# A change to a kernel

A Trainium2 kernel in Tile for eight cores. Each change is traced through the code before it is run; then its result is given, and at the end why.

## The inputs

From the reference program:

~~~python
D_MODEL = 1024
BATCH = 1
SEQ = 512
DEPTH = 1
ATTN_HEADS = 8
ATTN_HEAD_DIM = 64
ATTN_V_DIM = 2 * ATTN_HEAD_DIM
Q_BLOCK = 128
NUM_BUCKETS = 32
MAX_DISTANCE = 128
SSM_EXPAND = 2
SSM_D_INNER = SSM_EXPAND * D_MODEL
SSM_HEAD_DIM = 64
SSM_HEADS = SSM_D_INNER // SSM_HEAD_DIM
SSM_GROUPS = 4
SSM_HEADS_PER_GROUP = SSM_HEADS // SSM_GROUPS
SSM_STATE = 128
SSM_CONV = 4
SSM_CHUNK = 128
D_FF = 2816
FFN_CONV = 3
RMS_EPS = 1e-6
SUBLN_EPS = 1e-5
Q_COLS = ATTN_HEADS * 2 * ATTN_HEAD_DIM
K_COLS = ATTN_HEADS * 2 * ATTN_HEAD_DIM
V_COLS = ATTN_HEADS * ATTN_V_DIM
Z_COLS = SSM_D_INNER
BC_COLS = SSM_GROUPS * SSM_STATE
XBC_COLS = SSM_D_INNER + 2 * BC_COLS
DT_COLS = SSM_HEADS
GATE_COLS = 2 * D_MODEL
IN_COLS = Q_COLS + K_COLS + V_COLS + Z_COLS + XBC_COLS + DT_COLS + GATE_COLS
kernel_name = "hybrid_diffattn_mamba2_gated_convffn"
~~~

The reference program's inputs, by name, type and shape, before any split over the cores:

~~~text
x: bfloat16 [1, 512, 1024]
rel_bias: bfloat16 [32, 8]
norm_mix_g: bfloat16 [1, 1024]
w_in: bfloat16 [1, 1024, 10272]
q_norm_g: bfloat16 [1, 64]
k_norm_g: bfloat16 [1, 64]
lambda_q1: bfloat16 [1, 64]
lambda_k1: bfloat16 [1, 64]
lambda_q2: bfloat16 [1, 64]
lambda_k2: bfloat16 [1, 64]
attn_subln_g: bfloat16 [1, 128]
conv_ssm_w: bfloat16 [1, 4, 3072]
conv_ssm_b: bfloat16 [1, 3072]
dt_bias: bfloat16 [1, 32]
a_log: bfloat16 [1, 32]
d_skip: bfloat16 [1, 32]
ssm_norm_g: bfloat16 [1, 2048]
w_proj_attn: bfloat16 [1, 1024, 1024]
w_proj_ssm: bfloat16 [1, 2048, 1024]
w_out: bfloat16 [1, 1024, 1024]
norm_ffn_g: bfloat16 [1, 1024]
w_up: bfloat16 [1, 1024, 5632]
conv_ffn_w: bfloat16 [1, 3, 5632]
conv_ffn_b: bfloat16 [1, 5632]
w_down: bfloat16 [1, 2816, 1024]
~~~

## The kernel

This version passes the check below. Parts that the changes do not touch are left out, as marked.

~~~python
import ml_dtypes
import numpy as np
import concourse.bass as bass
from concourse import mybir
BF = mybir.dt.bfloat16
FH = mybir.dt.float16
F32 = mybir.dt.float32
A = mybir.ActivationFunctionType
OP = mybir.AluOpType
AX = mybir.AxisListType
ET = mybir.EngineType
GR = [list(range(8))]
def input_shard_spec():
    return {}
def _bucket(n):
    n = np.maximum(n, 0)
    nf = np.maximum(n, 1).astype(np.float32)
    large = 16 + (np.log(nf / np.float32(16)) / np.float32(np.log(128 / 16)) * np.float32(16)).astype(np.int32)
    return np.where(n < 16, n, np.minimum(large, 31))
def _consts():
    p = np.arange(128)
    eye = np.eye(128)
# ... lines 23 to 42 left out
def kernel(tc, ins, outs):
# ... lines 44 to 50 left out
    V, S, G, T, D = nc.vector, nc.scalar, nc.gpsimd, nc.tensor, nc.sync
    with tc.sbuf_pool(name="sb", bufs=1) as sb, tc.psum_pool(name="ps", bufs=6) as pp, \
            tc.tile_pool(name="dr", bufs=1, space=bass.MemoryType.DRAM) as dp, \
            tc.manual_schedule(engines={ET.PE, ET.Activation, ET.DVE, ET.SP}):
        TAGS = {}
        for tag, n, names in (
            ("t8a", 1, "hT oall"), ("dg4", 1, "dcw dfw"), ("wpa", 1, "wpa wdm0"), ("wpsA", 1, "wpsA wdm1"), ("wpsB", 1, "wpsB wdm2"),
            ("wxs", 1, "wxs everyA"), ("wz", 1, "wz everyB"),
            ("f2", 3, "qr kr orr acc am cf cfB cfC"), ("pad", 4, "padxs0 padxs1 padB padC up0 up1 up2 up3 up4 up5"),
            ("s1", 5, "qsq ksq osq ysq0 ysq1 dec0 dec1 dec2 dec3 yos0 yos1 sg0 sg1 sg2 cc0 cc1"),
            ("at", 4, "at0 at1 at2 at3 gT0 gT1 gT2"), ("u0", 1, "xw"), ("u1", 1, "wvd x1"), ("u2", 1, "mix qn"), ("u3", 1, "mxT kn"), ("u4", 1, "h2 cvB"),
# ... lines 62 to 66 left out
        def st(shape, dt, name):
            if name in TAGS:
                return sb.tile(shape, dt, name=name, tag=TAGS[name][0], bufs=TAGS[name][1])
            return sb.tile(shape, dt, name=name)
        def ps(dt=F32, n=512):
            return pp.tile([128, n], dt, name="bank", tag="bank")
        def psl(n=512):
            return pp.tile([128, n], F32, name="bankL", tag="bankL", bufs=2)
        def mm(o, l, r, start, stop):
            T.matmul(o, l, r, start=start, stop=stop, skip_group_check=True)
        wtile = st([128, 512], BF, "wtile")
        V.memset(wtile[:], 0.0)
        def warm(n):
            p_ = ps()
            for _ in range(n):
                mm(p_[:], wtile[:, 0:128], wtile[:], True, True)
        xt = st([128, 4, 1024], BF, "xt")
        ident = st([128, 128], FH, "ident")
        cbf = st([128, 3, 128], BF, "cbf")
        pk0 = st([8, 128], BF, "pk0")
        D.dma_start(out=xt[:, 0, :], in_=ins["x"][0, 0:128, :])
        S.dma_start(out=xt[:, 1, :], in_=ins["x"][0, 128:256, :])
        D.dma_start(out=xt[:, 2, :], in_=ins["x"][0, 256:384, :])
        S.dma_start(out=xt[:, 3, :], in_=ins["x"][0, 384:512, :])
        S.preload_act_table_set("natural_log_exp_and_others")
        D.dma_start(out=ident[:], in_=idd[:, :])
        D.dma_start(out=cbf[:], in_=cbfd[:, :].rearrange("p (a b) -> p a b", a=3))
        D.dma_start(out=pk0[:], in_=ins["norm_mix_g"][0].rearrange("(k p) -> k p", p=128))
        identb, trib, lowb = [cbf[:, i, :] for i in range(3)]
        oht = st([33, 384], FH, "oht")
        D.dma_start(out=oht[:], in_=ohd[:, :])
        relc = st([33, 1], BF, "relc")
        V.memset(relc[32:33, :], 1.0)
        D.dma_start(out=relc[0:32, :], in_=ins["rel_bias"][:, bass.ds(pid, 1)])
# ... lines 101 to 124 left out
        G.dma_start(out=dsk[:], in_=ins["d_skip"][0, bass.ds(pidg * 4, 4)].partition_broadcast(128))
        pf = st([4, 2, 352], BF, "pf")
        G.dma_start(out=pf[0:3, :, :], in_=ins["conv_ffn_w"][0].rearrange("t (h c) -> t h c", h=2)[:, :, bass.ds(pidg * 352, 352)])
        G.dma_start(out=pf[3:4, :, :], in_=ins["conv_ffn_b"].rearrange("t (h c) -> t h c", h=2)[:, :, bass.ds(pidg * 352, 352)])
        eps6 = st([128, 1], F32, "eps6")
        eps5 = st([128, 1], F32, "eps5")
# ... lines 131 to 149 left out
        def x_stats():
            for t2 in range(2):
                tt = slice(2 * t2, 2 * t2 + 2)
                for t in (2 * t2, 2 * t2 + 1):
                    S.activation(junk[:], xt[:, t, 0:512], A.Square, accum_out=ssx[:, 0, t:t + 1])
                    V.scalar_tensor_tensor(junk2[:], xt[:, t, 512:1024], 1.0, xt[:, t, 512:1024], OP.mult, OP.mult,
                                           accum_out=ssx[:, 1, t:t + 1])
                V.tensor_tensor(ssx[:, 0, tt], ssx[:, 0, tt], ssx[:, 1, tt], OP.add)
                S.activation(rstd[:, tt], ssx[:, 0, tt], A.Ln, scale=1.0 / 1024, bias=eps6[:])
                S.activation(rstd[:, tt], rstd[:, tt], A.Exp, scale=-0.5)
            for t in range(4):
                V.tensor_scalar(diag[:, t, :], ident[:], rstd[:, t:t + 1], None, OP.mult)
        win = ins["w_in"][0]
        def wload(name, c0, n, tile=None, sl=None, np_=2):
            t_ = tile if tile is not None else st([128, 8, n], BF, name)
            dst = t_[:] if sl is None else t_[:, :, sl[0]:sl[1]]
            kn_ = 8 // np_
            for kh in range(np_):
                D.dma_start(out=dst[:, kh * kn_:kh * kn_ + kn_, :], in_=win[kh * kn_ * 128:(kh + 1) * kn_ * 128, c0].rearrange("(k p) c -> p k c", p=128))
            return t_
# ... lines 170 to 173 left out
        wload("wdt", bass.ds(pid * 4 + 8192, 4), 4, wvd, (128, 132), np_=1)
        warm(8)
        g0p = psl(n=8)
        mm(g0p[:, 0:8], pk0[:], identb[0:8, 0:8], True, True)
        g0 = st([128, 8], F32, "g0")
        fp = psl(n=384)
        mm(fp[:, 0:384], relc[:].to_broadcast([33, 128]), oht[:], True, True)
        fv = st([128, 384], FH, "fv")
        x_stats()
        V.tensor_copy(g0[:], g0p[:])
        V.tensor_copy(fv[:], fp[:, 0:384])
        fdr = dp.tile([128, 384], FH, name="fdr")
        D.dma_start(out=fdr[:, :], in_=fv[:])
# ... lines 187 to 190 left out
        D.dma_start(out=tb[:], in_=fdr[:, :].flatten()[127:127 + 128 * 383].rearrange("(q w) -> q w", w=383)[:, 0:256])
        wz = wload("wz", bass.ds(pid * 256 + 3072, 256), 256)
        wg = st([128, 8, 2, 128], BF, "wg")
        for q in range(2):
            D.dma_start(out=wg[:, :, q, :], in_=win[:, bass.ds(pid * 128 + 8224 + q * 1024, 128)].rearrange("(k p) c -> p k c", p=128))
        sel16 = st([128, 2, 2, 128], FH, "sel16")
        D.dma_start(out=sel16[:], in_=s16d[:, :].rearrange("p (a b c) -> p a b c", a=2, b=2))
        sel32 = st([128, 2, 128], F32, "sel32")
        D.dma_start(out=sel32[:], in_=s32d[:, :].rearrange("p (a b) -> p a b", a=2))
        wpa = st([128, 8, 1024], BF, "wpa")
        wpad = ins["w_proj_attn"][0].rearrange("(k p) c -> p k c", p=128)
        for i in range(4):
            D.dma_start(out=wpa[:, 2 * i:2 * i + 2, :], in_=wpad[:, 2 * i:2 * i + 2, :])
        wps = [st([128, 8, 1024], BF, "wps" + c) for c in "AB"]
        wpsd = ins["w_proj_ssm"][0].rearrange("(k p) c -> p k c", p=128)
        for i in range(8):
            D.dma_start(out=wps[i // 4][:, 2 * (i % 4):2 * (i % 4) + 2, :], in_=wpsd[:, 2 * i:2 * i + 2, :])
        xr = st([128, 2, 256], BF, "xr")
        gfB = st([128, 256], BF, "gfB")
        for q4 in range(4):
            D.dma_start(out=xr[q4 * 32:q4 * 32 + 32],
                        in_=ins["x"][0, bass.ds(pid * 64, 64), q4 * 256:(q4 + 1) * 256].rearrange("(h t) c -> t h c", h=2))
            D.dma_start(out=gfB[q4 * 32:q4 * 32 + 32, :],
                        in_=ins["norm_ffn_g"][0, q4 * 256:(q4 + 1) * 256].partition_broadcast(32))
        wod = ins["w_out"][0].rearrange("(j r q c) n -> r j c q n", j=2, r=4, q=4)
        wo = st([128, 2, 4, 1024], BF, "wo")
        MW = (128, 128, 96)
        wu = st([128, 8, 704], BF, "wu")
        scr = dp.tile([4, 2], BF, name="scr")
        wdv = ins["w_down"][0].rearrange("(r c) n -> c r n", c=352)
        wdm = []
        def load_wo(r):
            for j in range(2):
                D.dma_start(out=wo[r * 32:r * 32 + 32, j, :, :], in_=wod[r, j])
        for r in range(3):
            load_wo(r)
        def load_wu(hf, kh):
            D.dma_start(out=wu[:, 4 * kh:4 * kh + 4, hf * 352:(hf + 1) * 352],
                        in_=ins["w_up"][0][512 * kh:512 * kh + 512, bass.ds(pid * 352 + hf * 2816, 352)].rearrange("(k p) c -> p k c", p=128))
        def load_wd(m, rs=(0, 2, 4, 6)):
            if len(wdm) == m:
                wdm.append(st([128, 8, 1024], BF, "wdm%d" % m))
            for r in rs:
                D.dma_start(out=wdm[m][0:MW[m], r:r + 2, :], in_=wdv[m * 128:m * 128 + MW[m], r:r + 2, :])
        hT = st([128, 8, 512], FH, "hT")
        hp = [ps() for k in range(6)]
        for t in range(4):
            for k in range(6):
                mm(hp[k][:, t * 128:(t + 1) * 128], xt[:, t, k * 128:(k + 1) * 128], diag[:, t, :], True, True)
        for k in range(8):
            if k < 6:
                p_ = hp[k]
            else:
                p_ = ps()
                for t in range(4):
                    mm(p_[:, t * 128:(t + 1) * 128], xt[:, t, k * 128:(k + 1) * 128], diag[:, t, :], True, True)
            if k % 2 == 0:
                S.activation(hT[:, k, :], p_[:], A.Copy, scale=g0[:, k:k + 1])
            else:
                V.tensor_scalar(hT[:, k, :], p_[:], g0[:, k:k + 1], None, OP.mult)
        def proj_into(p_, w, c0):
            for k in range(8):
                mm(p_[:], w[:, k, c0:c0 + 128], hT[:, k, :], k == 0, k == 7)
            return p_
        def projT(w, c0):
            return proj_into(ps(), w, c0)
        qp = projT(wq, 0)
        qsq = st([128, 512], BF, "qsq")
        S.activation(qsq[:], qp[:], A.Square)
        pcp = psl(n=32)
        for m in range(4):
            mm(pcp[:, m * 8:m * 8 + 8], pk[:, m, :], identb[0:8, 0:8], True, True)
        pc = st([128, 4, 8], F32, "pc")
        V.tensor_copy(pc[:].rearrange("p a b -> p (a b)"), pcp[:, 0:32])
        gq8 = st([128, 1], F32, "gq8")
        V.tensor_scalar(gq8[:], pc[:, 0, 6:7], 0.125, None, OP.mult)
        gsub = st([128, 1], F32, "gsub")
        V.tensor_scalar(gsub[:], pc[:, 2, 5:6], 0.8, None, OP.mult)
        kp = projT(wk, 0)
        ksq = st([128, 512], BF, "ksq")
        S.activation(ksq[:], kp[:], A.Square)
        def qk_norm(nm, p_, sq, gcol):
            s_ = ps()
            mm(s_[:], blkb[:], sq[:], True, True)
            r_ = st([128, 512], F32, nm + "r")
            S.activation(r_[:], s_[:], A.Ln, bias=eps6[:])
            S.activation(r_[:], r_[:], A.Exp, scale=-0.5)
            o_ = st([128, 512], FH, nm + "n")
            V.scalar_tensor_tensor(o_[:], p_[:], gcol, r_[:], OP.mult, OP.mult)
            return o_
        vrow = st([128, 4, 128], FH, "vrow")
        dtr = st([128, 4, 4], F32, "dtr")
        def v_part(t2):
            p_ = ps(n=264)
            for tt in range(2):
                t = t2 * 2 + tt
                for k in range(8):
                    mm(p_[:, tt * 132:tt * 132 + 132], hT[:, k, t * 128:(t + 1) * 128], wvd[:, k, :], k == 0, k == 7)
            pv = p_[:].rearrange("p (t c) -> p t c", t=2)
            V.tensor_tensor(dtr[:, 2 * t2:2 * t2 + 2, :], pv[:, :, 128:132], dtb[:].unsqueeze(1).to_broadcast([128, 2, 4]), OP.add)
            return pv
        vp0 = v_part(0)
# ... lines 293 to 302 left out
        S.activation(dta[:], dta[:], A.Exp)
        S.activation(dta[:], dta[:], A.Ln, bias=1.0)
        dt = st([128, 16], F32, "dt")
        V.scalar_tensor_tensor(dt[:], dtrf, 0.0, dta[:], OP.max, OP.add)
        adt = st([128, 4, 4], F32, "adt")
        V.scalar_tensor_tensor(adt[:], dt[:].rearrange("p (c h) -> p c h", c=4), -1.0,
# ... lines 309 to 311 left out
        for h in range(4):
            for c in range(4):
                G.tensor_scalar(wall[:, h, c, :], trib, adtf[:, c * 4 + h:c * 4 + h + 1], None, OP.mult)
        xpad, xc, cf = {}, {}, {}
        def pad_evac(nm, p_, on_act):
            xp = st([128, 516], BF, "pad" + nm)
            G.memset(xp[:, 0:4], 0.0)
            if on_act:
                S.activation(xp[:, 4:516], p_[:], A.Copy)
            else:
                V.tensor_copy(xp[:, 4:516], p_[:])
            xpad[nm] = xp
        def conv_head(m, nm, p_):
            pad_evac(nm, p_, True)
            f_ = st([128, 512], F32, "cf" + nm)
            S.activation(f_[:], p_[:], A.Identity, scale=pc[:, m, 3:4], bias=pc[:, m, 4:5])
            cf[nm] = f_
        def conv_taps(m, nm):
            f_ = cf[nm]
            for tap in range(3):
                V.scalar_tensor_tensor(f_[:], xpad[nm][:, 1 + tap:513 + tap], pc[:, m, tap:tap + 1], f_[:], OP.mult, OP.add)
        dcw = st([128, 8, 128], BF, "dcw")
        def conv_diag(m):
            for i in range(4 * m, 4 * m + 4):
                V.tensor_scalar(dcw[:, i, :], identb, pc[:, i // 4, i % 4:i % 4 + 1], None, OP.mult)
        dgd = st([128, 2, 128], BF, "dgd")
        dcol = st([128, 2], F32, "dcol")
        for hh in range(2):
            G.tensor_copy(dcol[hh * 64:hh * 64 + 64, :], dsk[hh * 64:hh * 64 + 64, hh:4:2])
        for j in range(2):
            G.tensor_scalar(dgd[:, j, :], identb, dcol[:, j:j + 1], None, OP.mult)
        Pm, rr, sms, mxs = {}, {}, {}, {}
        def scores_mm(i):
            w_ = (i + 1) * 128
            b0 = max(w_ - 256, 0)
            sp = []
            for m in range(2):
                s_ = ps()
                mm(s_[:, 0:w_], qn[64 * m:64 * m + 64, i * 128:(i + 1) * 128], kn[64 * m:64 * m + 64, 0:w_], True, False)
                mm(s_[:, b0:w_], ident[:], tb[:, 256 - (w_ - b0):256], False, True)
                sp.append(s_)
            return sp
        def softmax(i, sp):
            w_ = (i + 1) * 128
            sms[i] = st([128, 2], F32, "sm%d" % i)
            mxs[i] = st([128, 2], F32, "mx%d" % i)
            Pm[i] = []
            for m in range(2):
                V.tensor_reduce(mxs[i][:, m:m + 1], sp[m][:, 0:w_], AX.X, OP.max, negate=True)
                p_ = st([128, w_], FH, "P%d%d" % (i, m))
                S.activation(p_[:], sp[m][:, 0:w_], A.Exp, bias=mxs[i][:, m:m + 1], accum_out=sms[i][:, m:m + 1])
                Pm[i].append(p_)
        def softdiag(i):
            r_ = st([128, 2], F32, "rs%d" % i)
            V.reciprocal(r_[:], sms[i][:])
            V.tensor_tensor(r_[:, 1:2], r_[:, 1:2], nlam[:], OP.mult)
            dg = st([128, 2, 128], FH, "dg%d" % i)
            for m in range(2):
                V.tensor_scalar(dg[:, m, :], ident[:], r_[:, m:m + 1], None, OP.mult)
            rr[i] = dg
        dec, E_ = [], []
        def seg_dec(h):
            s_ = ps()
            mm(s_[:], lowb, wall[:, h].rearrange("p c t -> p (c t)"), True, True)
            d_ = st([128, 512], BF, "dec%d" % h)
            S.activation(d_[:], s_[:], A.Exp)
            dec.append(d_)
        zs, zg, ats, atp = {}, {}, {}, {}
        def conv_mm(m, nm):
            c_ = ps()
            for tap in range(4):
                mm(c_[:], dcw[:, 4 * m + tap, :], xpad[nm][:, 1 + tap:513 + tap], tap == 0, tap == 3)
            return c_
        def conv_act(m, nm, c_):
            o_ = st([128, 512], BF, "cv" + nm)
            if c_ is None:
                S.activation(o_[:], cf[nm][:], A.Silu)
            else:
                S.activation(o_[:], c_[:], A.Silu, bias=pc[:, m, 4:5])
            xc[nm] = o_
        def att_a(i):
            atp[i] = ps()
            for j in range(i + 1):
                sl = slice(j * 128, (j + 1) * 128)
                mm(atp[i][:, sl], Pm[i][0][:, sl], rr[i][:, 0, :], True, False)
                mm(atp[i][:, sl], Pm[i][1][:, sl], rr[i][:, 1, :], False, True)
        def att_evac(i, on_act=False):
            at = st([128, 512], FH, "at%d" % i)
            (S.copy if on_act else V.tensor_copy)(at[:, 0:(i + 1) * 128], atp[i][:, 0:(i + 1) * 128])
            ats[i] = at
        def att_o(i):
            for j in range(i + 1):
                mm(oT[:, i * 128:(i + 1) * 128], vrow[:, j, :], ats[i][:, j * 128:(j + 1) * 128], j == 0, j == i)
        def z_act(j):
            zs[j] = st([128, 512], BF, "zs%d" % j)
            S.activation(zs[j][:], zp[j][:], A.Silu)
        def z_gain(j):
            zg[j] = st([128, 512], BF, "zg%d" % j)
            S.activation(zg[j][:], zs[j][:], A.Copy, scale=pc[:, j, 5:6])
# ... lines 411 to 442 left out
        V.tensor_tensor(ex[:, 0:12], ltb[:, 16:28], ltb[:, 0:12], OP.subtract)
        V.tensor_tensor(ex[:, 12:20], ex[:, 0:8], ltb[:, 20:28], OP.add)
        V.tensor_tensor(ex[:, 20:24], ex[:, 12:16], ltb[:, 24:28], OP.add)
        S.activation(ex[:], ex[:], A.Exp)
        xs1p = projT(wxs, 128)
# ... lines 448 to 456 left out
        att_a(2)
        att_evac(2, True)
        pad_evac("xs1", xs1p, False)
        seg_dec(1)
        conv_diag(0)
        zp = [proj_into(psl(), wz, 0)]
        conv_diag(1)
        oT = psl()
        seg_dec(2)
        att_a(1)
# ... lines 467 to 476 left out
        def E_mm(j):
            s_ = ps()
            for hh in range(2):
                mm(s_[hh * 64:hh * 64 + 64, :], onesb[:, 0:64], wall[:, 2 * j + hh].rearrange("p c t -> p (c t)"), True, True)
            e_ = st([128, 384], BF, "E%d" % j)
            S.activation(e_[:], s_[:, 128:512], A.Exp)
            E_.append(e_)
        E_mm(0)
        onp = ps()
        mm(onp[:], o128b[:], osq[:], True, True)
        orr = st([128, 512], F32, "orr")
        S.activation(orr[:], onp[:], A.Ln, bias=eps5[:])
        S.activation(orr[:], orr[:], A.Exp, scale=-0.5)
        E_mm(1)
        S.preload_act_table_set("silu_and_others")
        conv_taps(3, "C")
        a2o = st([128, 8, 192], BF, "a2o")
        gp = []
        def gates_mm(s8s):
            for s8 in s8s:
                if s8 % 4 == 0:
                    gp.append(ps())
                s4 = s8 % 4
                for k in range(8):
                    for q in range(2):
                        mm(gp[-1][q * 64:q * 64 + 64, s4 * 128:(s4 + 1) * 128], hT[:, k, s8 * 64:s8 * 64 + 64],
                           wg[:, k, :, q * 64:q * 64 + 64], k == 0, k == 7)
        gs = {}
        def gates_act(sh):
            gs[sh] = st([128, 512], FH, "gs%d" % sh)
            S.activation(gs[sh][:], gp[sh][:], A.Tanh, scale=0.5)
        def gates_perm(sh):
            p_ = ps()
            gv = gs[sh][:].rearrange("p (s b c) -> p b s c", b=2, c=32)
            for H in range(2):
                for b in range(2):
                    mm(p_[:, 256 * H:256 * H + 256], sel16[:, H, b], gv[:, b], b == 0, b == 1)
            o_ = g2o[:, 4 * sh:4 * sh + 4, :].rearrange("p s (h f) -> p h s f", h=2)
            i_ = p_[:].rearrange("p (h s f) -> p h s f", h=2, s=4)
            for H in range(2):
                if sh:
                    V.tensor_scalar(o_[:, H], i_[:, H], 0.5, 0.5, OP.mult, OP.add)
                else:
                    S.activation(o_[:, H], i_[:, H], A.Identity, scale=0.5, bias=half[:])
        for j in range(2):
            cx = conv_mm(j, "xs%d" % j)
            conv_act(j, "xs%d" % j, cx)
        zp.append(proj_into(ps(), wz, 128))
        conv_act(2, "B", None)
        conv_act(3, "C", None)
        BT, CT = xc["B"], xc["C"]
        xrp = pp.tile([128, 16, 64], BF, name="bank", tag="bank")
        xrf = xrp[:].rearrange("p a b -> p (a b)")
        for c in range(4):
            for j in range(2):
                T.transpose(xrf[:, c * 256 + j * 128:c * 256 + j * 128 + 128], xc["xs%d" % j][:, c * 128:(c + 1) * 128], identb)
        xrow = st([128, 8, 64], BF, "xrow")
        S.copy(xrow[:], xrp[:, 0:8, :])
        xdt = st([128, 16, 64], BF, "xdt")
        xw = st([128, 24, 64], BF, "xw")
# ... lines 537 to 545 left out
        for j in range(4):
            n = 512 - 128 * j
            c_ = ps()
            mm(c_[:, 0:n], BT[:, j * 128:(j + 1) * 128], CT[:, j * 128:512], True, True)
            V.tensor_tensor(cbd[:, j, :], c_[:, 0:128], trib, OP.mult)
            if j < 3:
                o_ = st([128, 384], BF, "cbo%d" % j)
                S.copy(o_[:, 0:n - 128], c_[:, 128:n])
                cbo.append(o_)
        gates_mm((0, 1))
        z_act(0)
        Mh = [None] * 4
        cbf_ = cbd[:].rearrange("p c t -> p (c t)")
        def m_mul(h):
            Mh[h] = st([128, 512], BF, "M%d" % h)
            (G if h == 3 else V).tensor_tensor(Mh[h][:], dec[h][:], cbf_, OP.mult)
        m_mul(3)
        m_mul(0)
# ... lines 564 to 567 left out
        slot = {(0, 1): 0, (1, 2): 1, (2, 3): 2, (0, 2): 3, (1, 3): 4, (0, 3): 5}
        yos, yd = [], []
        for j in range(2):
            yo = ps()
            for i in range(1, 4):
                for jj in range(i):
                    sl_ = slot[(jj, i)]
                    mm(yo[:, i * 128:(i + 1) * 128], xw[:, sl_ * 4 + 2 * j:sl_ * 4 + 2 * j + 2, :].rearrange("p a b -> p (a b)"),
                       cbo[jj][:, (i - jj - 1) * 128:(i - jj) * 128], jj == 0, jj == i - 1)
            yos_ = st([128, 384], BF, "yos%d" % j)
            V.tensor_tensor(yos_[:], yo[:, 128:512], E_[j][:], OP.mult)
            yos.append(yos_)
            if j == 0:
                m_mul(2)
        for j in range(2):
            d_ = psl()
            mm(d_[:], dgd[:, j, :], xc["xs%d" % j][:], True, False)
            for hh in range(2):
                for c in range(4):
                    mm(d_[hh * 64:hh * 64 + 64, c * 128:(c + 1) * 128], xdt[:, c * 4 + 2 * j + hh, :],
                       Mh[2 * j + hh][:, c * 128:(c + 1) * 128], False, False)
            mm(d_[:, 128:512], identb, yos[j][:], False, True)
            yd.append(d_)
            V.tensor_tensor(a2o[:, :, 64 + 64 * j:128 + 64 * j], d_[:].rearrange("p (s t) -> p s t", s=8),
                            zg[j][:].rearrange("p (s t) -> p s t", s=8), OP.mult)
        gates_mm((2, 3))
        gates_act(0)
        g2o = st([128, 8, 128], BF, "g2o")
        D.dma_start(out=scr[3:4, :], in_=a2o[0:1, 7, 190:192])
        load_wo(3)
        a2i = st([128, 8, 192], BF, "a2i")
        with tc.collective(replica_groups=GR, shared_outs=[a2i[:]], sems=1) as cc:
            (rv,) = cc.sems
            inc = cc.remote_dma_broadcast_einops(a2i[:], a2o[:], remote_sem=rv, rearrange="R p S f -> S p R f")
            cc.wait_inc(rv, inc, acquire=[a2i[:]])
        gates_mm((4, 5, 6, 7))
        sqs = []
        for j in range(2):
            y_ = st([128, 512], BF, "y%d" % j)
            V.tensor_tensor(y_[:], yd[j][:], zs[j][:], OP.mult)
            q_ = st([128, 512], BF, "ysq%d" % j)
            S.activation(q_[:], y_[:], A.Square)
            sqs.append(q_)
        gates_act(1)
        gates_perm(0)
        statp = psl(n=8)
        for s8 in range(8):
            for j in range(2):
                for q in range(2):
                    mm(statp[q * 64:q * 64 + 64, s8:s8 + 1], sqs[j][:, s8 * 64:s8 * 64 + 64], onesb[:, 0:1], j == 0, j == 1)
        st2o = st([128, 8, 2], BF, "st2o")
        V.tensor_copy(st2o[:, :, 0:1], statp[:, 0:8].unsqueeze(2))
        V.tensor_tensor(st2o[:, :, 1:2], statp[:, 0:8].unsqueeze(2), st2o[:, :, 0:1], OP.subtract)
        S.preload_act_table_set("natural_log_exp_and_others")
        wpsv = [w[:].rearrange("p k (r q c) -> p k q r c", r=8, q=4) for w in wps]
        wpav = wpa[:].rearrange("p k (r q c) -> p k q r c", r=8, q=4)
        r8 = lambda ap: ap.rearrange("p (r c) -> p r c", r=8)
        sst = st([128, 4], F32, "sst")
        rg = st([128, 2, 4], F32, "rg")
        acc = st([128, 2, 256], F32, "acc")
        am = st([128, 2, 256], F32, "am")
        mix = st([128, 2, 256], BF, "mix")
        mxT = st([128, 2, 2, 128], BF, "mxT")
        x1 = st([128, 2, 256], F32, "x1")
        ss1 = st([128, 2], F32, "ss1")
        r1 = st([128, 2], F32, "r1")
        h2 = st([128, 2, 256], FH, "h2")
        pat, pg, mT, wop, p2s, hTp, mine, every = {}, {}, {}, {}, {}, {}, {}, {}
        ts = [slice(0, 32), slice(32, 64)]
        def attn_mm(H):
            pat[H] = ps(n=256)
            for R in range(8):
                for q in range(4):
                    mm(pat[H][q * 32:q * 32 + 32, :], a2i[:, R, 32 * H:32 * H + 32], wpav[:, R, q], R == 0, R == 7)
        def ssm_mm(H, g):
            pg[H, g] = ps(n=256)
            for kk in range(4):
                R, j = 2 * g + kk // 2, kk % 2
                c0 = 64 + 64 * j + 32 * H
                for q in range(4):
                    mm(pg[H, g][q * 32:q * 32 + 32, :], a2i[:, R, c0:c0 + 32], wpsv[g // 2][:, 4 * (g % 2) + kk, q], kk == 0, kk == 3)
        def am_v(H):
            V.tensor_tensor(r8(am[:, H]), r8(pat[H][:]), g2v[:, H, 0], OP.mult)
        def ssm_v(H, g):
            if g == 0:
                V.tensor_scalar(acc[:, H], pg[H, g][:], rg[:, H, 0:1], None, OP.mult)
            else:
                V.scalar_tensor_tensor(acc[:, H], pg[H, g][:], rg[:, H, g:g + 1], acc[:, H], OP.mult, OP.add)
        def mix_v(H):
            V.tensor_tensor(r8(acc[:, H]), r8(acc[:, H]), g2v[:, H, 1], OP.mult)
            V.tensor_tensor(mix[:, H], am[:, H], acc[:, H], OP.add)
        def mix_T(H):
            mT[H] = pp.tile([128, 2, 128], BF, name="bank", tag="bank")
            for j in range(2):
                T.transpose(mT[H][:, j, :], mix[:, H, j * 128:(j + 1) * 128], identb)
            S.copy(mxT[:, H], mT[H][:])
        def out_mm(H):
            wop[H] = ps(n=256)
            n = 0
            for j in range(2):
                for kq in range(4):
                    for q in range(4):
                        mm(wop[H][q * 32:q * 32 + 32, :], mxT[:, H, j, kq * 32:kq * 32 + 32],
                           wo[:, j, kq, q * 256:(q + 1) * 256], n == 0, n == 7)
                    n += 1
        def x1_v(H):
            V.tensor_tensor(x1[:, H], wop[H][:], xr[:, H], OP.add)
            S.activation(junk[:, 256 * H:256 * H + 256], x1[:, H], A.Square, accum_out=ss1[:, H:H + 1])
        def nrm(H):
            p2s[H] = ps(n=2)
            mm(p2s[H][:, 0:1], pair32, ss1[:, H:H + 1], True, True)
            S.activation(r1[:, H:H + 1], p2s[H][:, 0:1], A.Ln, bias=eps6[:])
            S.activation(r1[:, H:H + 1], r1[:, H:H + 1], A.Exp, scale=-0.5)
        def h2_v(H):
            V.scalar_tensor_tensor(h2[:, H], x1[:, H], r1[:, H:H + 1], gfB[:], OP.mult, OP.mult)
        def h2_T(H):
            hTp[H] = pp.tile([128, 2, 128], FH, name="bank", tag="bank")
            for j in range(2):
                T.transpose(hTp[H][:, j, :], h2[:, H, j * 128:(j + 1) * 128], ident[:])
            mn = st([128, 4, 2, 32], FH, "mine" + "AB"[H])
            S.copy(mn[:].rearrange("p q j t -> p j q t"), hTp[H][:].rearrange("p j (q t) -> p j q t", q=4))
            mine[H] = mn
            every[H] = st([128, 8, 8, 32], FH, "every" + "AB"[H])
            with tc.collective(replica_groups=GR, shared_outs=[every[H][:]], sems=1) as cc:
                (rv,) = cc.sems
                inc = cc.remote_dma_broadcast_einops(every[H][:].rearrange("p r k t -> p r (k t)"), mn[:].rearrange("p q j t -> p (q j t)"),
                                                     remote_sem=rv, repeat="R p f -> S p R f")
                cc.wait_inc(rv, inc, acquire=[every[H][:]])
        gates_perm(1)
        attn_mm(0)
        g2i = st([128, 8, 128], BF, "g2i")
        st2i = st([128, 8, 2], BF, "st2i")
        with tc.collective(replica_groups=GR, shared_outs=[st2i[:], g2i[:]], sems=2) as cc:
            i0 = cc.remote_dma_broadcast_einops(st2i[:], st2o[:],
                                                remote_sem=cc.sems[0], rearrange="R p S f -> S p R f")
            i1 = cc.remote_dma_broadcast_einops(g2i[:], g2o[:], remote_sem=cc.sems[1], rearrange="R p S f -> S p R f")
            cc.wait_inc(cc.sems[0], i0, acquire=[st2i[:]])
            cc.wait_inc(cc.sems[1], i1, acquire=[g2i[:]])
        g2v = g2i[:].rearrange("p r (h g c) -> p h g r c", h=2, g=2)
        D.dma_start(out=scr[0:1, :], in_=g2o[0:1, 7, 126:128])
        for kh in range(2):
            for hf in range(2):
                load_wu(hf, kh)
        load_wd(0, (0, 2))
        V.tensor_reduce(sst[:], st2i[:].rearrange("p (g b) e -> p g b e", b=2), AX.XY, OP.add)
        ssm_mm(0, 0)
        rgp = psl(n=8)
        for H in range(2):
            mm(rgp[:, 4 * H:4 * H + 4], sel32[:, H], sst[:], True, True)
        rgf = rg[:].rearrange("p h g -> p (h g)")
        S.activation(rgf, rgp[:, 0:8], A.Ln, bias=eps5[:])
        S.activation(rgf, rgf, A.Exp, scale=-0.5)
        ssm_v(0, 0)
        ssm_mm(0, 1)
        ssm_v(0, 1)
        ssm_mm(0, 2)
        ssm_v(0, 2)
        am_v(0)
        ssm_mm(0, 3)
        ssm_v(0, 3)
        mix_v(0)
        attn_mm(1)
        ssm_mm(1, 0)
        ssm_v(1, 0)
        mix_T(0)
        am_v(1)
        ssm_mm(1, 1)
        ssm_v(1, 1)
        out_mm(0)
        ssm_mm(1, 2)
        x1_v(0)
        ssm_v(1, 2)
        warm(1)
        nrm(0)
        ssm_mm(1, 3)
        ssm_v(1, 3)
        h2_v(0)
        V.tensor_tensor(r8(acc[:, 1]), r8(acc[:, 1]), g2v[:, 1, 1], OP.mult)
        V.tensor_tensor(mix[:, 1], am[:, 1], acc[:, 1], OP.add)
        h2_T(0)
        D.dma_start(out=scr[1:2, :], in_=mine[0][0:1, 0, 0, 0:2].bitcast(BF))
        load_wd(0, (4,))
        mix_T(1)
        warm(2)
        out_mm(1)
        x1_v(1)
        warm(2)
        nrm(1)
        h2_v(1)
        warm(2)
        h2_T(1)
        S.preload_act_table_set("silu_and_others")
        D.dma_start(out=scr[2:3, :], in_=mine[1][0:1, 0, 0, 0:2].bitcast(BF))
        load_wd(0, (6,))
        load_wd(1)
        load_wd(2)
        pfp = psl(n=32)
        V.memset(pfp[:], 0.0)
        for r in range(6):
            m = r % 3
            mm(pfp[0:MW[m], 4 * r:4 * r + 4], pf[:, r // 3, m * 128:m * 128 + MW[m]], identb[0:4, 0:4], True, True)
        pfc = st([128, 32], F32, "pfc")
        V.tensor_copy(pfc[:], pfp[:])
        dfw = st([128, 6, 128], BF, "dfw")
        for hf in range(2):
            for tap in range(3):
                c = 4 * (3 * hf + 2) + tap
                V.tensor_scalar(dfw[:, hf * 3 + tap, :], identb, pfc[:, c:c + 1], None, OP.mult)
        gT = [st([128, 512], BF, "gT%d" % m) for m in range(3)]
        gi = [st([128, 8, 64], BF, "gi%d" % m) for m in range(3)]
        V.memset(gT[2][96:128, :], 0.0)
        def exch3(m):
            with tc.collective(replica_groups=GR, shared_outs=[gi[m][:]], sems=1) as cc:
                (rv,) = cc.sems
                inc = cc.remote_dma_broadcast_einops(gi[m][:], gT[m][:].rearrange("p (s t) -> p s t", s=8), remote_sem=rv,
                                                     rearrange="R p S f -> S p R f")
                cc.wait_inc(rv, inc, acquire=[gi[m][:]])
        sgs, ups, upp, upf = {}, {}, {}, {}
        def up_part(r, i):
            hf, m = r // 3, r % 3
            M = MW[m]
            if i == 0:
                upp[r] = ps()
            o_ = upp[r][0:M, :].rearrange("p (r h t) -> p h r t", r=8, h=2)[:, i]
            for k in range(8):
                mm(o_, wu[:, k, hf * 352 + m * 128:hf * 352 + m * 128 + M], every[i][:, :, k, :], k == 0, k == 7)
        def up_evac(r):
            M = MW[r % 3]
            up = st([128, 514], BF, "up%d" % r)
            V.memset(up[:, 0:2], 0.0)
            S.copy(up[0:M, 2:514], upp[r][0:M, :])
            ups[r] = up
            if r != 5:
                upf[r] = st([128, 512], F32, "cf")
                S.activation(upf[r][0:M, :], upp[r][0:M, :], A.Identity, scale=pfc[0:M, 4 * r + 2:4 * r + 3],
                             bias=pfc[0:M, 4 * r + 3:4 * r + 4])
        def conv_dve(r):
            hf, m = r // 3, r % 3
            M = MW[m]
            u, f_ = ups[r], upf[r]
            V.scalar_tensor_tensor(f_[0:M, :], u[0:M, 0:512], pfc[0:M, 4 * r:4 * r + 1], f_[0:M, :], OP.mult, OP.add)
            if hf == 0:
                V.scalar_tensor_tensor(f_[0:M, :], u[0:M, 1:513], pfc[0:M, 4 * r + 1:4 * r + 2], f_[0:M, :], OP.mult, OP.add)
                sg = st([128, 512], BF, "sg%d" % m)
                S.activation(sg[0:M, :], f_[0:M, :], A.Silu)
                sgs[m] = sg
            else:
                c_ = st([128, 512], BF, "cc%d" % hf)
                V.scalar_tensor_tensor(c_[0:M, :], u[0:M, 1:513], pfc[0:M, 4 * r + 1:4 * r + 2], f_[0:M, :], OP.mult, OP.add)
                V.tensor_tensor(gT[m][0:M, :], c_[0:M, :], sgs[m][0:M, :], OP.mult)
        def conv_pe(r):
            hf, m = r // 3, r % 3
            M = MW[m]
            c_ = ps()
            for tap in range(3):
                mm(c_[0:M, :], dfw[0:M, hf * 3 + tap, 0:M], ups[r][0:M, tap:tap + 512], tap == 0, tap == 2)
            if hf == 0:
                sg = st([128, 512], BF, "sg%d" % m)
                S.activation(sg[0:M, :], c_[0:M, :], A.Silu, bias=pfc[0:M, 4 * r + 3:4 * r + 4])
                sgs[m] = sg
            else:
                V.scalar_tensor_tensor(gT[m][0:M, :], c_[0:M, :], pfc[0:M, 4 * r + 3:4 * r + 4], sgs[m][0:M, :], OP.add, OP.mult)
        up_part(0, 0)
        up_part(3, 0)
        up_part(1, 0)
        up_part(4, 0)
        up_part(0, 1)
        up_evac(0)
        up_part(3, 1)
        up_evac(3)
        conv_dve(0)
        up_part(1, 1)
        up_evac(1)
        conv_dve(3)
        exch3(0)
        up_part(4, 1)
        up_evac(4)
        conv_dve(1)
        up_part(2, 0)
        up_part(2, 1)
        up_evac(2)
        conv_dve(4)
        exch3(1)
        up_part(5, 0)
        up_part(5, 1)
        up_evac(5)
        conv_dve(2)
        pd = [psl(n=256) for i in range(2)]
        def down(i, m):
            M = MW[m]
            for R in range(8):
                for q in range(4):
                    mm(pd[i][q * 32:q * 32 + 32, 0:256], gi[m][0:M, R, 32 * i:32 * i + 32], wdm[m][0:M, R, q * 256:q * 256 + 256],
                       m == 0 and R == 0, m == 2 and R == 7)
        down(0, 0)
        conv_pe(5)
        exch3(2)
        down(1, 0)
        down(0, 1)
        oall = st([128, 2, 8, 256], BF, "oall")
        ov = out[0].rearrange("(r h t) c -> h t r c", h=2, t=32)
        obs = []
        for i in range(2):
# ... lines 871 to 873 left out
            ob = st([128, 256], BF, "ob%d" % i)
            V.tensor_tensor(ob[:], pd[i][:, 0:256], x1[:, i], OP.add)
            obs.append(ob)
        with tc.collective(replica_groups=GR, shared_outs=[oall[:, 0], oall[:, 1]], sems=2) as cc:
            incs = [cc.remote_dma_broadcast_einops(oall[:, i], obs[i][:], remote_sem=cc.sems[i], repeat="R p f -> S p R f") for i in range(2)]
            for i in range(2):
                cc.wait_inc(cc.sems[i], incs[i], acquire=[oall[:, i]])
        for i in range(2):
            for q in range(4):
                D.dma_start(out=ov[i][:, :, q * 256:(q + 1) * 256], in_=oall[q * 32:q * 32 + 32, i])
~~~

## The check

Each version is built for the chip and then run in the instruction-level simulator with its race detector on. The run must end, and the outputs must be finite and agree with the reference within bounds. A version can fail by a data race, a semaphore race, a deadlock, NaN or inf, wrong values, a read of memory that it has not written, or a refusal by the build. The simulator fills memory that was never written with NaN and refuses most reads of bytes that still belong to an earlier tile. Tile gives a tile its slot at its first write; tiles of one tag take their slots in the order in which the code first writes them, while other ready work may be reordered; a deadlock over slots is found when the kernel is built.

## Change 1, to the kernel above

~~~diff
--- before.py
+++ after.py
@@ -216,7 +216,7 @@
         wo = st([128, 2, 4, 1024], BF, "wo")
         MW = (128, 128, 96)
         wu = st([128, 8, 704], BF, "wu")
-        scr = dp.tile([4, 2], BF, name="scr")
+        scr = dp.tile([5, 2], BF, name="scr")
         wdv = ins["w_down"][0].rearrange("(r c) n -> c r n", c=352)
         wdm = []
         def load_wo(r):
@@ -600,7 +600,73 @@
             (rv,) = cc.sems
             inc = cc.remote_dma_broadcast_einops(a2i[:], a2o[:], remote_sem=rv, rearrange="R p S f -> S p R f")
             cc.wait_inc(rv, inc, acquire=[a2i[:]])
-        gates_mm((4, 5, 6, 7))
+        pfp = ps(n=32)
+        V.memset(pfp[:], 0.0)
+        for r in range(6):
+            m = r % 3
+            mm(pfp[0:MW[m], 4 * r:4 * r + 4], pf[:, r // 3, m * 128:m * 128 + MW[m]], identb[0:4, 0:4], True, True)
+        pfc = st([128, 32], F32, "pfc")
+        V.tensor_copy(pfc[:], pfp[:])
+        dfw = st([128, 6, 128], BF, "dfw")
+        for hf in range(2):
+            for tap in range(3):
+                c = 4 * (3 * hf + 2) + tap
+                V.tensor_scalar(dfw[:, hf * 3 + tap, :], identb, pfc[:, c:c + 1], None, OP.mult)
+        gT = [st([128, 512], BF, "gT%d" % m) for m in range(3)]
+        gi = [st([128, 8, 64], BF, "gi%d" % m) for m in range(3)]
+        V.memset(gT[2][96:128, :], 0.0)
+        def exch3(m):
+            with tc.collective(replica_groups=GR, shared_outs=[gi[m][:]], sems=1) as cc:
+                (rv,) = cc.sems
+                inc = cc.remote_dma_broadcast_einops(gi[m][:], gT[m][:].rearrange("p (s t) -> p s t", s=8), remote_sem=rv,
+                                                     rearrange="R p S f -> S p R f")
+                cc.wait_inc(rv, inc, acquire=[gi[m][:]])
+        sgs, ups, upp, upf = {}, {}, {}, {}
+        def up_part(r, i, ks=range(8)):
+            hf, m = r // 3, r % 3
+            M = MW[m]
+            if i == 0 and ks[0] == 0:
+                upp[r] = ps()
+            o_ = upp[r][0:M, :].rearrange("p (r h t) -> p h r t", r=8, h=2)[:, i]
+            for k in ks:
+                mm(o_, wu[:, k, hf * 352 + m * 128:hf * 352 + m * 128 + M], every[i][:, :, k, :], k == 0, k == 7)
+        def up_evac(r):
+            M = MW[r % 3]
+            up = st([128, 514], BF, "up%d" % r)
+            V.memset(up[:, 0:2], 0.0)
+            S.copy(up[0:M, 2:514], upp[r][0:M, :])
+            ups[r] = up
+            if r != 5:
+                upf[r] = st([128, 512], F32, "cf")
+                S.activation(upf[r][0:M, :], upp[r][0:M, :], A.Identity, scale=pfc[0:M, 4 * r + 2:4 * r + 3],
+                             bias=pfc[0:M, 4 * r + 3:4 * r + 4])
+        def conv_dve(r):
+            hf, m = r // 3, r % 3
+            M = MW[m]
+            u, f_ = ups[r], upf[r]
+            V.scalar_tensor_tensor(f_[0:M, :], u[0:M, 0:512], pfc[0:M, 4 * r:4 * r + 1], f_[0:M, :], OP.mult, OP.add)
+            if hf == 0:
+                V.scalar_tensor_tensor(f_[0:M, :], u[0:M, 1:513], pfc[0:M, 4 * r + 1:4 * r + 2], f_[0:M, :], OP.mult, OP.add)
+                sg = st([128, 512], BF, "sg%d" % m)
+                S.activation(sg[0:M, :], f_[0:M, :], A.Silu)
+                sgs[m] = sg
+            else:
+                c_ = st([128, 512], BF, "cc%d" % hf)
+                V.scalar_tensor_tensor(c_[0:M, :], u[0:M, 1:513], pfc[0:M, 4 * r + 1:4 * r + 2], f_[0:M, :], OP.mult, OP.add)
+                V.tensor_tensor(gT[m][0:M, :], c_[0:M, :], sgs[m][0:M, :], OP.mult)
+        def conv_pe(r):
+            hf, m = r // 3, r % 3
+            M = MW[m]
+            c_ = ps()
+            for tap in range(3):
+                mm(c_[0:M, :], dfw[0:M, hf * 3 + tap, 0:M], ups[r][0:M, tap:tap + 512], tap == 0, tap == 2)
+            if hf == 0:
+                sg = st([128, 512], BF, "sg%d" % m)
+                S.activation(sg[0:M, :], c_[0:M, :], A.Silu, bias=pfc[0:M, 4 * r + 3:4 * r + 4])
+                sgs[m] = sg
+            else:
+                V.scalar_tensor_tensor(gT[m][0:M, :], c_[0:M, :], pfc[0:M, 4 * r + 3:4 * r + 4], sgs[m][0:M, :], OP.add, OP.mult)
+        gates_mm((4, 5, 6))
         sqs = []
         for j in range(2):
             y_ = st([128, 512], BF, "y%d" % j)
@@ -608,16 +674,17 @@
             q_ = st([128, 512], BF, "ysq%d" % j)
             S.activation(q_[:], y_[:], A.Square)
             sqs.append(q_)
-        gates_act(1)
-        gates_perm(0)
         statp = psl(n=8)
         for s8 in range(8):
             for j in range(2):
                 for q in range(2):
                     mm(statp[q * 64:q * 64 + 64, s8:s8 + 1], sqs[j][:, s8 * 64:s8 * 64 + 64], onesb[:, 0:1], j == 0, j == 1)
+        gates_mm((7,))
         st2o = st([128, 8, 2], BF, "st2o")
         V.tensor_copy(st2o[:, :, 0:1], statp[:, 0:8].unsqueeze(2))
         V.tensor_tensor(st2o[:, :, 1:2], statp[:, 0:8].unsqueeze(2), st2o[:, :, 0:1], OP.subtract)
+        gates_act(1)
+        gates_perm(0)
         S.preload_act_table_set("natural_log_exp_and_others")
         wpsv = [w[:].rearrange("p k (r q c) -> p k q r c", r=8, q=4) for w in wps]
         wpav = wpa[:].rearrange("p k (r q c) -> p k q r c", r=8, q=4)
@@ -710,13 +777,13 @@
                 load_wu(hf, kh)
         load_wd(0, (0, 2))
         V.tensor_reduce(sst[:], st2i[:].rearrange("p (g b) e -> p g b e", b=2), AX.XY, OP.add)
-        ssm_mm(0, 0)
         rgp = psl(n=8)
         for H in range(2):
             mm(rgp[:, 4 * H:4 * H + 4], sel32[:, H], sst[:], True, True)
         rgf = rg[:].rearrange("p h g -> p (h g)")
         S.activation(rgf, rgp[:, 0:8], A.Ln, bias=eps5[:])
         S.activation(rgf, rgf, A.Exp, scale=-0.5)
+        ssm_mm(0, 0)
         ssm_v(0, 0)
         ssm_mm(0, 1)
         ssm_v(0, 1)
@@ -737,97 +804,28 @@
         ssm_mm(1, 2)
         x1_v(0)
         ssm_v(1, 2)
-        warm(1)
         nrm(0)
         ssm_mm(1, 3)
+        h2_v(0)
         ssm_v(1, 3)
-        h2_v(0)
         V.tensor_tensor(r8(acc[:, 1]), r8(acc[:, 1]), g2v[:, 1, 1], OP.mult)
+        h2_T(0)
         V.tensor_tensor(mix[:, 1], am[:, 1], acc[:, 1], OP.add)
-        h2_T(0)
         D.dma_start(out=scr[1:2, :], in_=mine[0][0:1, 0, 0, 0:2].bitcast(BF))
-        load_wd(0, (4,))
+        load_wd(0, (4, 6))
+        warm(1)
         mix_T(1)
         warm(2)
         out_mm(1)
         x1_v(1)
-        warm(2)
+        up_part(0, 0, range(0, 4))
         nrm(1)
         h2_v(1)
-        warm(2)
+        up_part(0, 0, range(4, 8))
         h2_T(1)
         S.preload_act_table_set("silu_and_others")
         D.dma_start(out=scr[2:3, :], in_=mine[1][0:1, 0, 0, 0:2].bitcast(BF))
-        load_wd(0, (6,))
         load_wd(1)
-        load_wd(2)
-        pfp = psl(n=32)
-        V.memset(pfp[:], 0.0)
-        for r in range(6):
-            m = r % 3
-            mm(pfp[0:MW[m], 4 * r:4 * r + 4], pf[:, r // 3, m * 128:m * 128 + MW[m]], identb[0:4, 0:4], True, True)
-        pfc = st([128, 32], F32, "pfc")
-        V.tensor_copy(pfc[:], pfp[:])
-        dfw = st([128, 6, 128], BF, "dfw")
-        for hf in range(2):
-            for tap in range(3):
-                c = 4 * (3 * hf + 2) + tap
-                V.tensor_scalar(dfw[:, hf * 3 + tap, :], identb, pfc[:, c:c + 1], None, OP.mult)
-        gT = [st([128, 512], BF, "gT%d" % m) for m in range(3)]
-        gi = [st([128, 8, 64], BF, "gi%d" % m) for m in range(3)]
-        V.memset(gT[2][96:128, :], 0.0)
-        def exch3(m):
-            with tc.collective(replica_groups=GR, shared_outs=[gi[m][:]], sems=1) as cc:
-                (rv,) = cc.sems
-                inc = cc.remote_dma_broadcast_einops(gi[m][:], gT[m][:].rearrange("p (s t) -> p s t", s=8), remote_sem=rv,
-                                                     rearrange="R p S f -> S p R f")
-                cc.wait_inc(rv, inc, acquire=[gi[m][:]])
-        sgs, ups, upp, upf = {}, {}, {}, {}
-        def up_part(r, i):
-            hf, m = r // 3, r % 3
-            M = MW[m]
-            if i == 0:
-                upp[r] = ps()
-            o_ = upp[r][0:M, :].rearrange("p (r h t) -> p h r t", r=8, h=2)[:, i]
-            for k in range(8):
-                mm(o_, wu[:, k, hf * 352 + m * 128:hf * 352 + m * 128 + M], every[i][:, :, k, :], k == 0, k == 7)
-        def up_evac(r):
-            M = MW[r % 3]
-            up = st([128, 514], BF, "up%d" % r)
-            V.memset(up[:, 0:2], 0.0)
-            S.copy(up[0:M, 2:514], upp[r][0:M, :])
-            ups[r] = up
-            if r != 5:
-                upf[r] = st([128, 512], F32, "cf")
-                S.activation(upf[r][0:M, :], upp[r][0:M, :], A.Identity, scale=pfc[0:M, 4 * r + 2:4 * r + 3],
-                             bias=pfc[0:M, 4 * r + 3:4 * r + 4])
-        def conv_dve(r):
-            hf, m = r // 3, r % 3
-            M = MW[m]
-            u, f_ = ups[r], upf[r]
-            V.scalar_tensor_tensor(f_[0:M, :], u[0:M, 0:512], pfc[0:M, 4 * r:4 * r + 1], f_[0:M, :], OP.mult, OP.add)
-            if hf == 0:
-                V.scalar_tensor_tensor(f_[0:M, :], u[0:M, 1:513], pfc[0:M, 4 * r + 1:4 * r + 2], f_[0:M, :], OP.mult, OP.add)
-                sg = st([128, 512], BF, "sg%d" % m)
-                S.activation(sg[0:M, :], f_[0:M, :], A.Silu)
-                sgs[m] = sg
-            else:
-                c_ = st([128, 512], BF, "cc%d" % hf)
-                V.scalar_tensor_tensor(c_[0:M, :], u[0:M, 1:513], pfc[0:M, 4 * r + 1:4 * r + 2], f_[0:M, :], OP.mult, OP.add)
-                V.tensor_tensor(gT[m][0:M, :], c_[0:M, :], sgs[m][0:M, :], OP.mult)
-        def conv_pe(r):
-            hf, m = r // 3, r % 3
-            M = MW[m]
-            c_ = ps()
-            for tap in range(3):
-                mm(c_[0:M, :], dfw[0:M, hf * 3 + tap, 0:M], ups[r][0:M, tap:tap + 512], tap == 0, tap == 2)
-            if hf == 0:
-                sg = st([128, 512], BF, "sg%d" % m)
-                S.activation(sg[0:M, :], c_[0:M, :], A.Silu, bias=pfc[0:M, 4 * r + 3:4 * r + 4])
-                sgs[m] = sg
-            else:
-                V.scalar_tensor_tensor(gT[m][0:M, :], c_[0:M, :], pfc[0:M, 4 * r + 3:4 * r + 4], sgs[m][0:M, :], OP.add, OP.mult)
-        up_part(0, 0)
         up_part(3, 0)
         up_part(1, 0)
         up_part(4, 0)
@@ -839,6 +837,8 @@
         up_part(1, 1)
         up_evac(1)
         conv_dve(3)
+        D.dma_start(out=scr[4:5, :], in_=gT[0][0:1, 510:512])
+        load_wd(2)
         exch3(0)
         up_part(4, 1)
         up_evac(4)
~~~

### Trace

1. The hunks in the diff's order.
   - `scr` grows from `[4, 2]` to `[5, 2]` (DRAM, BF).
   - The `pfp`/`pfc`/`dfw`/`gT`/`gi`/`exch3`/up/conv block moves ahead of the second gate group. `pfp` changes from `psl` (tag bankL, 2) to `ps` (tag bank, 6).
   - `up_part` gains `ks`.
   - `gates_mm((4, 5, 6, 7))` splits into `(4, 5, 6)` and, after `statp`'s matmuls, `(7,)`. `gates_act(1)` and `gates_perm(0)` go after `st2o`.
   - `ssm_mm(0, 0)` goes after `rgp` and its activations.
   - One `warm(1)` moves. `h2_v(0)` goes before `ssm_v(1, 3)`, and `h2_T(0)` before the `mix[:, 1]` add.
   - `load_wd(0, (4, 6))` merges two loads. `up_part(0, 0)` runs in halves around `nrm(1)`/`h2_v(1)`, replacing two `warm(2)`.
   - `load_wd(2)` moves behind a new DMA from `gT[0]` to `scr[4:5]`.

2. `scr`: the index 4:5 fits five rows. The source `gT[0][0:1, 510:512]` is two BF elements, the same shape and dtype as `scr[4:5, :]`. Its writer is the last line of `conv_dve(3)`, `V.tensor_tensor(gT[m][0:M, :], ...)` with m = 0, M = 128, printed just before the DMA. Tile sees that write followed by the read. `exch3(0)` also only reads `gT[0]`. No write meets either read.

3. `pfp` early. Is each operand ready? `pf` is loaded by two G DMAs near the start, rows 0:3 and 3:4, so all four rows of `identb[0:4, 0:4]`'s contraction exist. `V.memset(pfp[:], 0.0)` is an fp32 PSUM write by VectorE, which is legal. For r = 0 the columns are 0:4 on 128 rows; r = 2 gives 8:12 on 96 rows; r = 5 gives 20:24 on 96 rows. Columns 24:32, and rows 96:128 of the two short groups, keep the memset's zeros. Each matmul has start True. The Trainium skill says that this clears bits over the bank and quadrants but leaves data, so earlier columns survive. `V.tensor_copy(pfc[:], pfp[:])` therefore reads only written data.

4. Tags for the moved tiles. `dfw` shares dg4 (one slot) with `dcw`; `dcw`'s readers are `conv_mm(0..1)`, issued well before, and no `dcw` access comes later. `gT` shares "at" (four slots) with `at0`..`at3`. Their readers are `att_o`, which feed `oT`; `osq` is already consumed by `onp` before this point. The first writes among gT stay in the old order: gT2 (memset), gT0, gT1. `gi` gets no write until `exch3`, still in order 0, 1, 2. TAGS lines 62 to 66 are not printed, so a tag for `pfc` or `gi` cannot be read. SBUF gains no new tile name.

5. Could the bank tag now lock up? First writes from the last `cbd` products: c0, c1, c2, c3, gp0, yo0, yo1, pfp, gp1, perm0, perm1, pat0, pg00, pg01, pg02, pg03, pat1. Under reuse six tiles later, pfp follows c1 (read by `cbd` and `S.copy`), perm0 follows gp0's successors c-tiles and gp0 itself precedes perm1.
   Counted exactly, the tile six back in the order of first writes is c2 for gp1, c3 for perm0, gp0 for perm1 (freed by `gates_act(0)`), yo0 for pat0, yo1 for pg00, pfp for pg01 (freed by the copy to `pfc`), gp1 for pg02 (freed by `gates_act(1)`), perm0 for pg03, perm1 for pat1. Every release stands earlier in the code. `zp[1]` is also a bank; its `z_act(1)` is not printed, but its result must exist for `zg[1]` in the a2o product, before pfp.

6. Banks in the tail: pg10, mT0, pg11, wop0, pg12, p2s0, pg13, hTp0, warm, mT1, warm, wop1, upp0, p2s1, hTp1, upp3, upp1, upp4, upp2, upp5. Six back: p2s0 after pat1 (`am_v(1)` earlier), pg13 after pg10, hTp0 after mT0, warm after pg11, mT1 after wop0 (`x1_v(0)`), warm after pg12 (`ssm_v(1, 2)`), wop1 after p2s0, upp0 after pg13 (`ssm_v(1, 3)`), p2s1 after hTp0, hTp1 after warm, upp3 after mT1, upp1 after warm, upp4 after wop1 (`x1_v(1)`), upp2 after upp0 (`up_evac(0)` earlier), upp5 after p2s1. No wait points forward. BankL is now yd0, yd1, statp, rgp, pd0, pd1: statp waits for yd0's `y_` multiply, rgp for yd1's, pd0 for statp's copies and subtract, pd1 for rgp's Ln. All stand earlier.

7. The split gates. `gates_mm((4, 5, 6))` appends gp1 at s8 = 4; s8 = 7 has 7 % 4 = 3, so it uses `gp[-1]`, which is still gp1, because `pfp` and `statp` are not in `gp`. It writes columns 384:512. Its start at k = 0 clears bits of finished groups only. `gates_act(1)` reads the whole bank after that. Tanh still precedes the natural-log preload, and `gates_perm(0)` uses Identity with `half`. VectorE reads `statp` while TensorE fills gp1: different banks, so no collision.

8. The split `up_part(0, 0)`. First call: ks[0] = 0, so `upp[0]` is made, k = 0 starts, k = 1..3 add. Second call: ks[0] = 4, the same tile, k = 4..7 add, stop at 7. Does anything in between clear its bits? `nrm(1)` writes p2s1, another bank, and no other matmul lands there. The skill's zero region is one 2 KiB bank, so the partial sum stands. `up_part(0, 1)` starts in that bank only after k = 7, and leaves the finished columns' data alone. Defaults: `range(8)[0]` is 0, so other r values allocate as before.

9. Does that half block the machine? TensorE now needs `every[0]` and `wu` before issuing `h2_T(1)`. `every[0]` needs each core's `mine[0]`, which depends on `h2_T(0)`, issued before on every core. Its receiving buffer is wxs's slot, whose reader `projT(wxs, ...)` is long past. It does not depend on the second exchange, which comes after. `wu` is loaded on SP after `scr[0:1]`, which needs only `g2o`, and before `load_wd(0, (0, 2))`, which waits for wpa's last reader `attn_mm(1)`. That reader needs nothing later on SP. No cycle closes.

10. Weight loads. `load_wd(1)` and `load_wd(2)` take wpsA's and wpsB's slots after all `ssm_mm`. At `load_wd(2)` the list holds two tiles, so `len(wdm) == m` creates the third. The SP wait for `gT[0]` needs up parts 0 and 3, `wu` and `every`, none queued behind it on SP. `down` with m = 2 is in unprinted lines 871 to 873, later in the code, so its producer is already issued.

11. Reordered vector work. `h2_v(0)` needs `r1` from `nrm(0)`, which needs `x1_v(0)`; none depends on `ssm_v(1, 3)`. `h2_T(0)` reads half 0 only, and `mix_T(1)` still follows the `mix[:, 1]` add. `ssm_v(0, 0)` follows `rg`'s Exp as before. The arithmetic is unchanged.

12. Nothing found fails. The riskiest new access is TensorE's read of `every[0]` ahead of `h2_T(1)`; `cc.wait_inc(rv, inc, acquire=[every[H][:]])` inside `h2_T(0)`, issued earlier, closes it. The residual doubt is the unprinted TAGS lines. The forecast is a pass.

Verdict before the run: it passes the check (chance of passing: 90 in 100).

### Result

The version passed the check.

## Why change 1 passed

A near version deadlocked:

~~~text
concourse.bass_interp.DeadlockException: Deadlock detected!
Tile bankL_902 (needed by I-903, InstMemset from kernel.py::604) is waiting for a slot of tag 'bankL' (without tag= or offset=, a tile's tag is its name) of pool 'ps' (bufs=2); all of that tag's slots are held by bankL_834, bankL_846.
If the tiles on a line above must be live at the same time, raise bufs= for their tag or give some of them another tag.
Core 0, ins I-904, InstMatmult from kernel.py::76 deadlocked waiting for instruction I-903, InstMemset from kernel.py::604 to complete in instruction I-904
[cut]
~~~

From that version to this one:

~~~diff
--- before.py
+++ after.py
@@ -601,5 +601,5 @@
             inc = cc.remote_dma_broadcast_einops(a2i[:], a2o[:], remote_sem=rv, rearrange="R p S f -> S p R f")
             cc.wait_inc(rv, inc, acquire=[a2i[:]])
-        pfp = psl(n=32)
+        pfp = ps(n=32)
         V.memset(pfp[:], 0.0)
         for r in range(6):
~~~

The place most easily broken is the first write of `pfp`. The moved block now stands before the loop holding `V.tensor_tensor(y_[:], yd[j][:], zs[j][:], OP.mult)`, the last reads of `yd[0]` and `yd[1]`. Both tiles come from `psl`, tag `bankL`, with `bufs=2`.

In the near version `pfp = psl(n=32)` asks for a third `bankL` tile while both are live. `V.memset(pfp[:], 0.0)` then waits for a slot that only later instructions on the same in-order vector queue would free. The message fits: `bankL_902`, needed by I-903, an `InstMemset`, finds the slots held by `bankL_834` and `bankL_846`, and matmul I-904 waits for I-903. These are the two `yd` tiles: no other `psl` call stands between their loop and `pfp`, and with two slots `yd[1]` can only have taken the one that `yd[0]` does not hold.

`pfp = ps(n=32)` draws from `bank`, six slots, whose earlier tiles have all their readers earlier in the code. `bankL` then runs `yd[0]`, `yd[1]`, `statp`, `rgp`, `pd`, each needing only readers already issued.

In the kernel before the change, `pfp = psl(n=32)` stood after `h2_T(1)`. By then `yd`, `statp` and `rgp` had been read.

The deciding rule comes from the message and the check's slot statement: a tile takes a slot at its first write, and a tag has only `bufs` of them. The near version gives no program, so nothing reaches a chip.

The trace in hindsight. The forecast was right. Steps 5 and 6 decided it: step 5 finds a `bank` slot for `pfp`, with six-back predecessor c1 already read, and step 6 recounts `bankL` as yd0, yd1, statp, rgp, pd0, pd1 without `pfp`. The trace did not spell out that `psl` there would lock; the near version's run shows it. Recounted, one clause is false: step 5 first calls the c-tiles successors of gp0, though they are written before it; its exact count six back, perm0 after c3, is right as a count. Step 6 gives no predecessor for the first five banks of its list, pg10 to pg12, which follow pat0 and pg00 to pg03, all read earlier. It also omits the bank of `conv_pe(5)`, which takes a slot after `hTp1`, read long before. Step 4 left the tags of `pfc` and `gi` open, and step 5 leaned on an unprinted `z_act(1)`; the pass settles both for slots and build. Step 10 leaned on the unprinted lines for `down` with m = 2.

To carry over. When a block that allocates a PSUM tile is moved earlier, list the tiles of its tag still live at the new place and check that each one's last reader stands before the new tile's first write on its in-order engine, or use a tag with a free slot.
